# A change to a kernel

A Trainium2 kernel in Tile. Each change is traced through the code before it is run; then its result is given, and at the end why.

## The inputs

From the reference program:

~~~python
D_MODEL = 1024
BATCH = 1
SEQ = 1024
DEPTH = 1
MEM_LEN = 256
N_MLSTM_HEADS = 4
MLSTM_HEAD_DIM = 128
MLSTM_WIDTH = N_MLSTM_HEADS * MLSTM_HEAD_DIM
CONV_WIDTH = 4
MLSTM_CHUNK = 128
N_DIFF_HEADS = 4
DIFF_QK_DIM = 64
DIFF_V_DIM = 2 * DIFF_QK_DIM
DIFF_WIDTH = N_DIFF_HEADS * DIFF_V_DIM
Q_BLOCK = 128
N_MEM_HEADS = 4
MEM_HEAD_DIM = 128
MEM_WIDTH = N_MEM_HEADS * MEM_HEAD_DIM
MIX_WIDTH = MLSTM_WIDTH + DIFF_WIDTH + MEM_WIDTH
IN_WIDTHS = (MLSTM_WIDTH, MLSTM_WIDTH, MLSTM_WIDTH,
             2 * N_DIFF_HEADS * DIFF_QK_DIM, 2 * N_DIFF_HEADS * DIFF_QK_DIM, DIFF_WIDTH, DIFF_WIDTH,
             MEM_WIDTH, MEM_WIDTH)
IN_WIDTH = 4608
NORM_EPS = 1e-6
kernel_name = 'hybrid_mlstm_diffattn_memxattn'
_first_inputs = setup_inputs
_narrow_inputs = setup_inputs
~~~

The reference program's inputs, by name, type and shape:

~~~text
x: float32 [1, 1024, 1024]
mem: float32 [1, 256, 1024]
norm_g: float32 [1, 1024]
w_in: float32 [1, 1024, 4608]
conv_w: float32 [1, 4, 512]
conv_b: float32 [1, 512]
wq_m: float32 [1, 4, 128, 128]
wk_m: float32 [1, 4, 128, 128]
wv_m: float32 [1, 4, 128, 128]
w_if: float32 [1, 1536, 8]
b_if: float32 [1, 8]
mnorm_g: float32 [1, 512]
skip_m: float32 [1, 512]
lam_q1: float32 [1, 64]
lam_k1: float32 [1, 64]
lam_q2: float32 [1, 64]
lam_k2: float32 [1, 64]
dnorm_g: float32 [1, 512]
mem_norm_g: float32 [1, 1024]
w_mem_kv: float32 [1, 1024, 1024]
w_out: float32 [1, 1536, 1024]
final_g: float32 [1024]
~~~

## The kernel

This version passes the check below.

~~~python
from contextlib import ExitStack
import concourse.bass as bass
import concourse.tile as tile
from concourse import mybir
from concourse.masks import make_identity
from concourse._compat import with_exitstack
F32 = mybir.dt.float32
F32R = mybir.dt.float32r
BF16 = mybir.dt.bfloat16
AF = mybir.ActivationFunctionType
ALU = mybir.AluOpType
AX = mybir.AxisListType
P = 128
S = 1024
D = 1024
NB = 8
H = 4
EPS = 1e-6
NEG = -1.0e30
LAM_INIT = 0.2
CS = float(P) ** -0.5
POOL_LO = ("wkm0", "wkm1")
BUFS = {"h": 16, "w": 8, "g": 7, "qk": 11, "vd": 4, "p": 4, "pT": 2, "od": 2}
WIDE = ("qk", "od")
C_XM, C_OM, C_ZM, C_QD, C_KD, C_VD, C_ZD, C_QC, C_ZC = [512 * i for i in range(9)]
@with_exitstack
def hybrid_layer(ctx: ExitStack, tc: tile.TileContext, x, mem, norm_g, w_in, conv_w, conv_b, wq_m, wk_m,
                 wv_m, w_if, b_if, mnorm_g, skip_m, lam_q1, lam_k1, lam_q2, lam_k2, dnorm_g, mem_norm_g,
                 w_mem_kv, w_out, final_g, out):
    nc = tc.nc
    act, dve, pool, pe = nc.scalar, nc.vector, nc.gpsimd, nc.tensor
    load = nc.sync.dma_start
    store = nc.sync.dma_start
    x, mem, w_in, w_mem_kv, w_out, out = x[0], mem[0], w_in[0], w_mem_kv[0], w_out[0], out[0]
    cst = ctx.enter_context(tc.tile_pool(name="cst", bufs=1))
    sm = ctx.enter_context(tc.tile_pool(name="sm", bufs=3))
    ps = ctx.enter_context(tc.tile_pool(name="ps", bufs=2, space=bass.MemoryType.PSUM))
    dr = ctx.enter_context(tc.tile_pool(name="dr", bufs=1, space=bass.MemoryType.DRAM))
    big = ctx.enter_context(tc.tile_pool(name="big", bufs=1))
    def slot(tag, name, dt=F32, n=1024):
        tile_ = big.tile([P, max(n, 1032) if tag in WIDE else n], dt, tag=tag, bufs=BUFS[tag], name=name)
        return tile_[:, :n] if tag in WIDE else tile_
    def half(name):
        return slot("g", name, n=512)
    def pj(name):
        return ps.tile([P, 512], F32, tag="pj", name=name)
    def po(name):
        return ps.tile([P, 512], F32, tag="o", name=name)
    def pbig(name):
        return ps.tile([P, 1024], F32, tag="s", name=name)
    act.preload_act_table_set("natural_log_exp_and_others")
    ident = cst.tile([P, P], F32, name="ident")
    make_identity(nc, ident)
    identb = cst.tile([P, P], BF16, name="identb")
    dve.tensor_copy(out=identb, in_=ident)
    maskb = cst.tile([P, P], BF16, name="maskb")
    dve.memset(maskb, 0.0)
    pool.affine_select(out=maskb, in_=maskb, pattern=[[-1, P]], compare_op=ALU.is_ge, fill=NEG, base=0,
                       channel_multiplier=1)
    mhalf = cst.tile([P, 8], F32, name="mhalf")
    dve.memset(mhalf, -0.5)
    def rsqrt_mean(dst, ssq, n, width, tag):
        t = sm.tile([P, 8], F32, tag="rs", name=f"rs_{tag}")
        dve.tensor_scalar(out=t[:, :width], in0=ssq, scalar1=1.0 / n, scalar2=EPS, op0=ALU.mult, op1=ALU.add)
        pool.tensor_tensor(out=dst, in0=t[:, :width], in1=mhalf[:, :width], op=ALU.pow)
    def split(dst_hi, dst_lo, src):
        act.activation(dst_hi, src, AF.Copy)
        dve.tensor_tensor(out=dst_lo, in0=src, in1=dst_hi.bitcast(F32), op=ALU.subtract)
    def split_w(hi, lo, raw, lo_eng=None):
        pool.tensor_scalar(out=hi, in0=raw, scalar1=1.0, scalar2=0.0, op0=ALU.mult, op1=ALU.add)
        (lo_eng or dve).tensor_tensor(out=lo, in0=raw, in1=hi.bitcast(F32), op=ALU.subtract)
    def sigmoid(dst, src, tmp):
        act.activation(tmp, src, AF.Exp, scale=-1.0)
        act.activation(tmp, tmp, AF.Ln, bias=1.0)
        act.activation(dst, tmp, AF.Exp, scale=-1.0)
    stream, raws = [], {}
    def plan_w(src, c0, tag, wide=False, wtag="w", rtag="w"):
        v = src.rearrange("(k p) c -> p k c", p=P)
        for g in range(2 if wide else 1):
            ap = v[:, 4 * g:4 * g + 4, c0:c0 + 256] if wide else v[:, :, c0:c0 + P]
            stream.append((f"{tag}{g}" if wide else tag, ap, 4 if wide else 8, wtag, rtag))
    for h in range(H):
        plan_w(w_mem_kv, h * P, f"wkm{h}")
    for cg in range(2):
        plan_w(w_mem_kv, 512 + 256 * cg, f"wvm{cg}", True, "qk")
    for h in range(H):
        plan_w(w_in, C_QC + h * P, f"wqc{h}")
        plan_w(w_in, C_ZC + h * P, f"wzc{h}")
    for cg in range(2):
        plan_w(w_in, C_VD + 256 * cg, f"wvd{cg}", True)
    for h in range(H):
        for c0, n_, hh in ((C_QD, "wqd", h), (C_KD, "wkd", h), (C_ZD, "wzd", h - 1)):
            if hh >= 0:
                plan_w(w_in, c0 + hh * P, f"{n_}{hh}")
    plan_w(w_in, C_OM, "wom0", True)
    plan_w(w_in, C_ZD + 3 * P, "wzd3")
    for h in range(H):
        plan_w(w_in, C_XM + h * P, f"wxm{h}")
    plan_w(w_in, C_OM + 256, "wom1", True)
    for h in range(H):
        plan_w(w_in, C_ZM + h * P, f"wzm{h}", False, "w", "w" if h < 3 else "vd")
    def fetch_w(n):
        while len(raws) < min(n, len(stream)):
            tag, ap, kk, _, rtag = stream[len(raws)]
            raw = raws[tag] = slot(rtag, f"{tag}r")
            load(out=raw.rearrange("p (k c) -> p k c", k=kk), in_=ap)
    def load_w(tag):
        i = [e[0] for e in stream].index(tag)
        fetch_w(i + 1 + (tag != "wzc1"))
        kk, wtag = stream[i][2:4]
        hi, lo = [slot(wtag, f"{tag}{part}", F32R) for part in range(2)]
        split_w(hi, lo, raws[tag], pool if tag in POOL_LO else None)
        return [v.rearrange("p (k c) -> p k c", k=kk) for v in (hi, lo)]
    def load_w256(tag):
        return [load_w(f"{tag}{g}") for g in range(2)]
    def hT_ap(t, k, part, c0, n):
        return hT[t, k // 2, part][:, k % 2, c0:c0 + n]
    def proj_T(w, t, tag):
        acc = pj(tag)
        n = 0
        for k in range(8):
            for wp, hp in ((0, 0), (0, 1), (1, 0)):
                pe.matmul(acc, lhsT=w[wp][:, k, :], rhs=hT_ap(t, k, hp, 0, 512), start=n == 0, stop=n == 23)
                n += 1
        return acc
    def proj_N(w2, b, tag):
        acc = pj(tag)[:, :256]
        n = 0
        for k in range(8):
            for hp, wp in ((0, 0), (0, 1), (1, 0)):
                pe.matmul(acc, lhsT=hT_ap(b // 4, k, hp, (b % 4) * P, P), rhs=w2[k // 4][wp][:, k % 4, :],
                          start=n == 0, stop=n == 23)
                n += 1
        return acc
    Y = dr.tile([NB, P, 8, P], F32, name="Yd")
    def store_y(kt, t, ap):
        store(out=Y[4 * t:4 * t + 4, :, kt, :].rearrange("b p s -> p b s"),
              in_=ap.rearrange("p (b s) -> p b s", b=4))
    def norm_transpose(src, blocks, g_, tag, sink):
        gbc, gsrc = g_
        for b in blocks:
            xt = slot("p", f"{tag}x{b}")
            load(out=xt, in_=src[b * P:(b + 1) * P, :])
            if b == 0 and gsrc is not None:
                load(out=gbc, in_=gsrc[0].partition_broadcast(P))
            xn = slot("pT", f"{tag}n{b}")
            ssq = sm.tile([P, 1], F32, tag="ssq", name=f"{tag}ssq{b}")
            act.activation(xn, xt, AF.Square, accum_out=ssq)
            rstd = sm.tile([P, 1], F32, tag="rstd", name=f"{tag}rstd{b}")
            rsqrt_mean(rstd, ssq, D, 1, f"{tag}{b}")
            dve.scalar_tensor_tensor(out=xn, in0=xt, scalar=rstd, in1=gbc, op0=ALU.mult, op1=ALU.mult)
            pt = pbig(f"{tag}pt{b}")
            for k in range(8):
                pe.transpose(out=pt[:, k * P:(k + 1) * P], in_=xn[:, k * P:(k + 1) * P], identity=ident)
            for k0, kk, dhi, dlo in sink(b):
                split(dhi, dlo, pt[:, k0 * P:(k0 + kk) * P].rearrange("p (k t) -> p k t", k=kk))
    mT = [[slot("vd", f"mT{g}{part}", F32R).rearrange("p (k m) -> p k m", k=4) for part in range(2)]
          for g in range(2)]
    hT = {}
    for t in range(2):
        for kp in range(4):
            for part in range(2):
                hT[t, kp, part] = slot("h", f"hT{t}{kp}{part}", F32R).rearrange("p (k t) -> p k t", k=2)
    def m_sink(b):
        return [[4 * g, 4] + [mT[g][part][:, :, b * P:(b + 1) * P] for part in range(2)] for g in range(2)]
    def x_sink(b):
        c = slice((b % 4) * P, (b % 4 + 1) * P)
        return [[2 * kp, 2] + [hT[b // 4, kp, part][:, :, c] for part in range(2)] for kp in range(4)]
    mgbc = slot("qk", "mgbc")
    gbc = slot("od", "gbc")
    norm_transpose(mem, range(2), (mgbc, mem_norm_g), "m", m_sink)
    kmh = slot("qk", "kmh", F32R).rearrange("p (h m) -> p h m", h=H)
    kml = slot("qk", "kml", F32R).rearrange("p (h m) -> p h m", h=H)
    vm = slot("qk", "vm").rearrange("p (b c) -> p b c", b=2)
    def km_head(h):
        w = load_w(f"wkm{h}")
        acc = pj(f"km{h}")[:, :256]
        n = 0
        for k in range(8):
            for wp, mp_ in ((0, 0), (0, 1), (1, 0)):
                pe.matmul(acc, lhsT=w[wp][:, k, :], rhs=mT[k // 4][mp_][:, k % 4, :], start=n == 0, stop=n == 23)
                n += 1
        split(kmh[:, h, :], kml[:, h, :], acc)
    def vm_cols(cg):
        w2 = load_w256(f"wvm{cg}")
        for b in range(2):
            acc = pj(f"vm{cg}{b}")[:, :256]
            n = 0
            for k in range(8):
                for mp_, wp in ((0, 0), (0, 1), (1, 0)):
                    pe.matmul(acc, lhsT=mT[k // 4][mp_][:, k % 4, b * P:(b + 1) * P],
                              rhs=w2[k // 4][wp][:, k % 4, :], start=n == 0, stop=n == 23)
                    n += 1
            act.activation(vm[:, b, cg * 256:(cg + 1) * 256], acc, AF.Copy)
    wcomb = cst.tile([P, 64], F32, name="wcomb")
    def gate_weights():
        wif = sm.tile([P, 12, 8], F32, tag="wif", bufs=1, name="wif")
        load(out=wif, in_=w_if[0].rearrange("(g p) c -> p g c", p=P))
        wsrc, wt = slot("p", "wsrc"), slot("pT", "wt")
        pc = po("wcp")
        for g, src in enumerate((wq_m, wk_m, wv_m)):
            half_ = slice((g % 2) * 512, (g % 2) * 512 + 512)
            raw, wT = wsrc[:, half_], wt[:, half_]
            load(out=raw.rearrange("p (h e) -> p h e", h=H), in_=src[0].rearrange("h d e -> d h e"))
            pt = po(f"wtp{g}")
            for h in range(H):
                pe.transpose(out=pt[:, h * P:(h + 1) * P], in_=raw[:, h * P:(h + 1) * P], identity=ident)
            act.activation(wT, pt, AF.Copy)
            if g == 1:
                for h in range(H):
                    for i in range(2):
                        pe.matmul(pc[:, h * 8:h * 8 + 8], lhsT=wt[:, i * 512 + h * P:i * 512 + (h + 1) * P],
                                  rhs=wif[:, 4 * i + h, :], start=i == 0, stop=i == 1)
        for h in range(H):
            pe.matmul(pc[:, 32 + h * 8:40 + h * 8], lhsT=wt[:, h * P:(h + 1) * P], rhs=wif[:, 8 + h, :], start=True,
                      stop=True)
        dve.tensor_copy(out=wcomb, in_=pc[:, :64])
    qc, szc = {}, {}
    wc_ = {}
    def cross_weights(h):
        qc[h] = slot("qk", f"qch{h}", F32R), slot("qk", f"qcl{h}", F32R)
        szc[h] = slot("od", f"szc{h}", n=1032)[:, :1024]
        wc_[h] = load_w(f"wqc{h}"), load_w(f"wzc{h}")
    def cross_proj(h, t):
        (qh, ql), sz = qc[h], szc[h]
        c = slice(t * 512, t * 512 + 512)
        split(qh[:, c], ql[:, c], proj_T(wc_[h][0], t, f"qc{h}{t}"))
        acc = proj_T(wc_[h][1], t, f"zc{h}{t}")
        sigmoid(sz[:, c], acc, sz[:, c])
        dve.tensor_tensor(out=sz[:, c], in0=acc, in1=sz[:, c], op=ALU.mult)
    def cross_core(h, t):
        (qh, ql), sz = qc[h], szc[h]
        sc = pbig(f"sc{h}{t}").rearrange("p (b m) -> p b m", b=4)
        for b in range(4):
            tok = slice((4 * t + b) * P, (4 * t + b + 1) * P)
            for n, (a_, b_) in enumerate(((qh, kmh), (qh, kml), (ql, kmh))):
                pe.matmul(sc[:, b, :], lhsT=a_[:, tok], rhs=b_[:, h, :], start=n == 0, stop=n == 2)
        nb = sm.tile([P, 4], F32, tag="cnb", name=f"cnb{h}{t}")
        dve.tensor_reduce(out=nb, in_=sc, op=ALU.max, axis=AX.X)
        dve.tensor_scalar(out=nb, in0=nb, scalar1=-CS, scalar2=None, op0=ALU.mult)
        pr = slot("p", f"cp{h}{t}").rearrange("p (b m) -> p b m", b=4)
        sums = sm.tile([P, 4], F32, tag="csum", name=f"csum{h}{t}")
        for b in range(4):
            act.activation(pr[:, b, :], sc[:, b, :], AF.Exp, scale=CS, bias=nb[:, b:b + 1],
                           accum_out=sums[:, b:b + 1])
        dve.reciprocal(out=sums, in_=sums)
        for b in range(4):
            pool.tensor_scalar(out=pr[:, b, :], in0=pr[:, b, :], scalar1=sums[:, b:b + 1], scalar2=0.0,
                               op0=ALU.mult, op1=ALU.add)
        pT = [slot(t_, f"cpT{t_}{h}{t}", F32R).rearrange("p (m s) -> p m s", m=2) for t_ in ("p", "pT")]
        for m in range(2):
            pt = po(f"cpt{h}{t}{m}")
            for b in range(4):
                pe.transpose(out=pt[:, b * P:(b + 1) * P], in_=pr[:, b, m * P:(m + 1) * P], identity=ident)
            split(pT[0][:, m, :], pT[1][:, m, :], pt)
        acc = po(f"oc{h}{t}")
        for m in range(2):
            for n, (a_, b_) in enumerate(((vmh, 0), (vml, 0), (vmh, 1))):
                pe.matmul(acc, lhsT=a_[:, m, h * P:(h + 1) * P], rhs=pT[b_][:, m, :], start=m == 0 and n == 0,
                          stop=m == 1 and n == 2)
        c = slice(t * 512, t * 512 + 512)
        dve.tensor_tensor(out=sz[:, c], in0=acc, in1=sz[:, c], op=ALU.mult)
        store_y(4 + h, t, sz[:, c])
    def x_block(b):
        norm_transpose(x, (b,), (gbc, norm_g if b == 0 else None), "x", x_sink)
    km_head(0)
    km_head(1)
    x_block(0)
    km_head(2)
    x_block(1)
    km_head(3)
    x_block(2)
    vm_cols(0)
    x_block(3)
    vm_cols(1)
    cross_weights(0)
    x_block(4)
    cross_proj(0, 0)
    x_block(5)
    cross_weights(1)
    x_block(6)
    cross_proj(1, 0)
    x_block(7)
    vmh = slot("qk", "vmh", F32R).rearrange("p (b c) -> p b c", b=2)
    vml = slot("qk", "vml", F32R).rearrange("p (b c) -> p b c", b=2)
    split_w(vmh, vml, vm, pool)
    mn = cst.tile([P, H], F32, name="mn")
    sk = cst.tile([P, H], F32, name="sk")
    cb = cst.tile([P, H], F32, name="cb")
    cw = cst.tile([P, 4, H], F32, name="cw")
    bif = cst.tile([P, 8], F32, name="bif")
    load(out=mn, in_=mnorm_g[0].rearrange("(h p) -> p h", p=P))
    load(out=sk, in_=skip_m[0].rearrange("(h p) -> p h", p=P))
    load(out=cb, in_=conv_b[0].rearrange("(h p) -> p h", p=P))
    for k in range(4):
        load(out=cw[:, k, :], in_=conv_w[0][k].rearrange("(h p) -> p h", p=P))
    load(out=bif, in_=b_if[0].partition_broadcast(P))
    dnc = cst.tile([P, H], F32, name="dnc")
    load(out=dnc, in_=dnorm_g[0].rearrange("(h p) -> p h", p=P))
    dve.tensor_scalar(out=dnc, in0=dnc, scalar1=1.0 - LAM_INIT, scalar2=None, op0=ALU.mult)
    lamt = slot("p", "lamt")
    lamv = lamt[:, :256].rearrange("p (i e) -> p i e", i=4)
    for i, v in enumerate((lam_q1, lam_k1, lam_q2, lam_k2)):
        load(out=lamv[:, i, :], in_=v[0].partition_broadcast(P))
    nlam = cst.tile([P, 1], F32, name="nlam")
    lt = lamt[:, 256:384].rearrange("p (i e) -> p i e", i=2)
    ls = cst.tile([P, 2], F32, name="ls")
    for i in range(2):
        dve.tensor_tensor(out=lt[:, i, :], in0=lamv[:, 2 * i, :], in1=lamv[:, 2 * i + 1, :], op=ALU.mult)
    dve.tensor_reduce(out=ls, in_=lt, op=ALU.add, axis=AX.X)
    act.activation(ls, ls, AF.Exp)
    dve.tensor_tensor(out=nlam, in0=ls[:, 1:2], in1=ls[:, 0:1], op=ALU.subtract)
    dve.tensor_scalar(out=nlam, in0=nlam, scalar1=LAM_INIT, scalar2=None, op0=ALU.subtract)
    gate_weights()
    cross_proj(0, 1)
    cross_proj(1, 1)
    for h in range(H):
        if h > 1:
            cross_weights(h)
            for t in range(2):
                cross_proj(h, t)
        if h == H - 1:
            wvd0 = load_w256("wvd0")
        for t in range(2):
            cross_core(h, t)
    lo64, hi64 = slice(0, 64), slice(64, 128)
    QA, KA, KB, od_, ssq_, zg = {}, {}, {}, {}, {}, {}
    def diff_proj(h):
        w = load_w(f"wqd{h}")
        q = QA[h] = [slot("qk", f"QA{h}{m}", F32R) for m in range(2)]
        for t in range(2):
            c = slice(t * 512, t * 512 + 512)
            acc = proj_T(w, t, f"qd{h}{t}")
            for m, src, oth in ((0, lo64, hi64), (1, hi64, lo64)):
                act.activation(q[m][src, c], acc[src], AF.Copy)
                dve.tensor_tensor(out=q[m][oth, c], in0=acc[src], in1=q[m][src, c].bitcast(F32), op=ALU.subtract)
        w = load_w(f"wkd{h}")
        ka = KA[h] = [slot("qk", f"KA{h}{m}", F32R) for m in range(2)]
        kb = KB[h] = slot("qk", f"KB{h}", F32R)
        for t in range(2):
            c = slice(t * 512, t * 512 + 512)
            acc = proj_T(w, t, f"kd{h}{t}")
            for m, src, oth in ((0, lo64, hi64), (1, hi64, lo64)):
                for dst in (src, oth):
                    act.activation(ka[m][dst, c], acc[src], AF.Copy)
                dve.tensor_tensor(out=kb[src, c], in0=acc[src], in1=ka[m][src, c].bitcast(F32), op=ALU.subtract)
    def diff_block(h, j):
        if h not in od_:
            od_[h] = slot("od", f"od{h}", n=1032)[:, :1024].rearrange("p (b c) -> p b c", b=NB)
            ssq_[h] = sm.tile([P, NB], F32, tag="dssq", name=f"dssq{h}")
        od, ssq = od_[h], ssq_[h]
        n = (j + 1) * P
        nb = sm.tile([P, 2], F32, tag="dnb", name=f"dnb{h}{j}")
        sums = sm.tile([P, 2], F32, tag="dsum", name=f"dsum{h}{j}")
        pp = []
        for m in range(2):
            sc = pbig(f"ds{h}{j}{m}")
            lhs = QA[h][m][:, j * P:(j + 1) * P]
            hi = (lo64, hi64)[m]
            for c0 in range(0, n, 512):
                w_ = min(512, n - c0)
                last = c0 + w_ == n
                pe.matmul(sc[:, c0:c0 + w_], lhsT=lhs, rhs=KA[h][m][:, c0:c0 + w_], start=True, stop=False)
                pe.matmul(sc[:, c0:c0 + w_], lhsT=lhs[hi], rhs=KB[h][hi, c0:c0 + w_], start=False, stop=not last)
                if last:
                    pe.matmul(sc[:, n - P:n], lhsT=identb, rhs=maskb, start=False, stop=True)
            dve.tensor_reduce(out=nb[:, m:m + 1], in_=sc[:, :n], op=ALU.max, axis=AX.X)
            dve.tensor_scalar(out=nb[:, m:m + 1], in0=nb[:, m:m + 1], scalar1=-0.125, scalar2=None, op0=ALU.mult)
            p_ = slot("p", f"dp{h}{j}{m}")
            act.activation(p_[:, :n], sc[:, :n], AF.Exp, scale=0.125, bias=nb[:, m:m + 1], accum_out=sums[:, m:m + 1])
            pp.append(p_)
        dve.reciprocal(out=sums, in_=sums)
        dve.tensor_tensor(out=sums[:, 1:2], in0=sums[:, 1:2], in1=nlam, op=ALU.mult)
        pool.tensor_scalar(out=pp[1][:, :n], in0=pp[1][:, :n], scalar1=sums[:, 1:2], scalar2=0.0, op0=ALU.mult,
                           op1=ALU.add)
        dve.scalar_tensor_tensor(out=pp[0][:, :n], in0=pp[0][:, :n], scalar=sums[:, 0:1], in1=pp[1][:, :n],
                                 op0=ALU.mult, op1=ALU.add)
        pT = slot("pT", f"dpT{h}{j}")
        for g in range(0, j + 1, 4):
            cnt = min(4, j + 1 - g)
            pt = po(f"dpt{h}{j}{g}")
            for i in range(cnt):
                pe.transpose(out=pt[:, i * P:(i + 1) * P], in_=pp[0][:, (g + i) * P:(g + i + 1) * P], identity=ident)
            if g:
                dve.tensor_copy(out=pT[:, g * P:(g + cnt) * P], in_=pt[:, :cnt * P])
            else:
                act.activation(pT[:, g * P:(g + cnt) * P], pt[:, :cnt * P], AF.Copy)
        acc = po(f"dov{h}{j}")[:, :P]
        for i in range(j + 1):
            pe.matmul(acc, lhsT=pT[:, i * P:(i + 1) * P], rhs=vd[h][:, i, :], start=i == 0, stop=i == j)
        dve.tensor_copy(out=od[:, j, :], in_=acc)
        sq = sm.tile([P, P], F32, tag="dsq", name=f"dsq{h}{j}", bufs=2)
        act.activation(sq, acc, AF.Square, accum_out=ssq[:, j:j + 1])
    def diff_z(h):
        w = load_w(f"wzd{h}")
        for t in range(2):
            acc = proj_T(w, t, f"zd{h}{t}")
            sg = zg[h, t] = half(f"szd{h}{t}")
            sigmoid(sg, acc, sg)
            dve.scalar_tensor_tensor(out=sg, in0=acc, scalar=dnc[:, h:h + 1], in1=sg, op0=ALU.mult, op1=ALU.mult)
    def diff_finish(h):
        od = od_[h]
        rstd = sm.tile([P, NB], F32, tag="drstd", name=f"drstd{h}")
        rsqrt_mean(rstd, ssq_[h], P, NB, f"d{h}")
        for j in range(NB):
            pool.tensor_scalar(out=od[:, j, :], in0=od[:, j, :], scalar1=rstd[:, j:j + 1], scalar2=0.0,
                               op0=ALU.mult, op1=ALU.add)
        for t in range(2):
            sg = zg[h, t]
            pt = po(f"dot{h}{t}")
            for i in range(4):
                pe.transpose(out=pt[:, i * P:(i + 1) * P], in_=od[:, 4 * t + i, :], identity=ident)
            dve.tensor_tensor(out=sg, in0=pt, in1=sg, op=ALU.mult)
            store_y(h, t, sg)
    vd = [slot("vd", f"vd{h}").rearrange("p (b c) -> p b c", b=NB) for h in range(H)]
    def vd_cols(cg, w2=None):
        w2 = w2 or load_w256(f"wvd{cg}")
        for b in range(NB):
            acc = proj_N(w2, b, f"vd{cg}{b}")
            act.activation(vd[2 * cg][:, b, :], acc[:, :P], AF.Copy)
            dve.tensor_copy(out=vd[2 * cg + 1][:, b, :], in_=acc[:, P:])
    vd_cols(0, wvd0)
    vd_cols(1)
    diff_proj(0)
    SOd = [dr.tile([P, 512], F32, name=f"SOd{b}") for b in range(NB)]
    def om_cols(cg):
        w2 = load_w256(f"wom{cg}")
        for b in range(NB):
            acc = proj_N(w2, b, f"om{cg}{b}")
            so = half(f"so{cg}{b}")[:, :256]
            sigmoid(so, acc, so)
            store(out=SOd[b][:, cg * 256:(cg + 1) * 256], in_=so)
    for h in range(H):
        for i, j in enumerate((0, 7, 1, 6, 2, 5, 3, 4)):
            diff_block(h, j)
            if h and i == 2:
                diff_finish(h - 1)
        if h + 1 < H:
            diff_proj(h + 1)
        diff_z(h)
        if h == 2:
            om_cols(0)
    xm, xcv = [], []
    for h in range(H):
        xm.append(slot("qk" if h < 3 else "vd", f"xm{h}"))
        xcv.append(slot("qk" if h < 3 else "vd", f"xcv{h}"))
    wkm, wvm, wqs = slot("qk", "wkm"), slot("qk", "wvm"), slot("qk", "wqs")
    wkc = wkm[:, :544].rearrange("p (h e) -> p h e", h=H)
    wvc = wvm[:, :544].rearrange("p (h e) -> p h e", h=H)
    wq = wqs[:, :512].rearrange("p (h e) -> p h e", h=H)
    SG = wqs[:, 512:].rearrange("p (b k c) -> p b k c", b=NB, k=8)
    def mlstm_weights():
        load(out=wq, in_=wq_m[0].rearrange("h d e -> d h e"))
        load(out=wkc[:, :, :P], in_=wk_m[0].rearrange("h d e -> d h e"))
        load(out=wvc[:, :, :P], in_=wv_m[0].rearrange("h d e -> d h e"))
        for i, dst in enumerate((wkc, wvc)):
            pool.tensor_scalar(out=dst[:, :, P:], in0=wcomb[:, 32 * i:32 * i + 32].rearrange("p (h c) -> p h c", h=H),
                               scalar1=1.0, scalar2=0.0, op0=ALU.mult, op1=ALU.add)
    QKd = dr.tile([NB, P, 2, H, P], F32, name="QKd")
    SKd = dr.tile([NB, P, H, P], F32, name="SKd")
    KVd = dr.tile([NB, P, 1024], F32, name="KVd")
    SZd = [dr.tile([4, P, 512], F32, name=f"SZd{t}") for t in range(2)]
    def xm_proj(h):
        w = load_w(f"wxm{h}")
        for t in range(2):
            act.activation(xm[h][:, t * 512:(t + 1) * 512], proj_T(w, t, f"xm{h}{t}"), AF.Copy)
        xc = xcv[h]
        act.activation(xc, xm[h], AF.Identity, scale=cw[:, 3, h:h + 1], bias=cb[:, h:h + 1])
        for k in range(3):
            d = 3 - k
            dve.scalar_tensor_tensor(out=xc[:, d:], in0=xm[h][:, :S - d], scalar=cw[:, k, h:h + 1], in1=xc[:, d:],
                                     op0=ALU.mult, op1=ALU.add)
        sg = slot("p", f"xsg{h}")
        sigmoid(sg, xc, sg)
        dve.tensor_tensor(out=xc, in0=xc, in1=sg, op=ALU.mult)
    def qk_head(h):
        xh, xl = slot("qk", f"xh{h}", F32R), slot("qk", f"xl{h}", F32R)
        split(xh, xl, xcv[h])
        for t in range(2):
            c = slice(t * 512, t * 512 + 512)
            tmp = slot("pT" if t else "qk", f"qkt{h}{t}")[:, :1024]
            for i in range(2):
                acc = po(f"qk{h}{t}{i}")
                for n, (a_, b_) in enumerate(((0, xh), (0, xl), (1, xh))):
                    pe.matmul(acc, lhsT=wqk[a_][:, i, h, :], rhs=b_[:, c], start=n == 0, stop=n == 2)
                act.activation(tmp[:, i * 512:(i + 1) * 512], acc, AF.Copy, scale=1.0 if i else CS)
            for i in range(2):
                store(out=QKd[4 * t:4 * t + 4, :, i, h, :].rearrange("b p s -> p b s"),
                      in_=tmp[:, i * 512:(i + 1) * 512].rearrange("p (b s) -> p b s", b=4))
        tmp = slot("od", f"skx{h}", n=1032)[:, :1024]
        pool.tensor_scalar(out=tmp, in0=xcv[h], scalar1=sk[:, h:h + 1], scalar2=0.0, op0=ALU.mult, op1=ALU.add)
        store(out=SKd[:, :, h, :].rearrange("b p s -> p b s"), in_=tmp.rearrange("p (b s) -> p b s", b=NB))
    def kv_block(b):
        tok = slice(b * P, (b + 1) * P)
        kv = slot("od", f"kv{b}")
        v4 = kv[:, 512:].rearrange("p (g h c) -> p g h c", g=2, h=2)
        sgv = SG[:, b].rearrange("p (s g h) c -> p s g h c", s=2, g=2)
        pk = [po(f"ka{b}{g}")[:, :272].rearrange("p (h c) -> p h c", h=2) for g in range(2)]
        pv = pbig(f"vb{b}")
        for h in range(H):
            pe.matmul(pk[h // 2][:, h % 2, :], lhsT=xcv[h][:, tok], rhs=wkc[:, h, :], start=True, stop=True)
        for h in range(H):
            o = (h // 2) * 512 + (h % 2) * 136
            pe.matmul(pv[:, o:o + 136], lhsT=xm[h][:, tok], rhs=wvc[:, h, :], start=True, stop=True)
        vb = pv.rearrange("p (g r) -> p g r", g=2)[:, :, :272].rearrange("p g (h c) -> p g h c", h=2)
        for g in range(2):
            act.activation(kv[:, g * 256:(g + 1) * 256].rearrange("p (h c) -> p h c", h=2), pk[g][:, :, :P], AF.Copy)
            dve.tensor_copy(out=sgv[:, 0, g], in_=pk[g][:, :, P:])
        dve.tensor_copy(out=v4, in_=vb[:, :, :, :P])
        dve.tensor_copy(out=sgv[:, 1], in_=vb[:, :, :, P:])
        store(out=KVd[b], in_=kv)
    RBd = dr.tile([2, H, S], F32, name="RBd")
    DCd = dr.tile([H, NB], F32, name="DCd")
    dec = cst.tile([P, H, NB], F32, name="dec")
    colA = cst.tile([P, NB, H], F32, name="colA")
    colW = cst.tile([P, NB, H], F32, name="colW")
    colE = cst.tile([P, NB, H], F32, name="colE")
    def gates():
        G = cst.tile([P, NB, 8], F32, name="G")
        dve.tensor_reduce(out=G, in_=SG.rearrange("p b k c -> p b c k"), op=ALU.add, axis=AX.X)
        dve.tensor_tensor(out=G, in0=G, in1=bif.unsqueeze(1).broadcast_to([P, NB, 8]), op=ALU.add)
        LF = cst.tile([P, NB, H], F32, name="LF")
        L2 = cst.tile([P, NB, H], F32, name="L2")
        act.activation(L2, G[:, :, 4:], AF.Abs)
        act.activation(L2, L2, AF.Exp, scale=-1.0)
        act.activation(L2, L2, AF.Ln, bias=1.0)
        dve.tensor_scalar(out=LF, in0=G[:, :, 4:], scalar1=0.0, scalar2=None, op0=ALU.min)
        dve.tensor_tensor(out=LF, in0=LF, in1=L2, op=ALU.subtract)
        pf, pi = pbig("pf"), pbig("pi")
        for b in range(NB):
            pe.transpose(out=pf[0:H, b * P:(b + 1) * P], in_=LF[:, b, :], identity=ident)
        for b in range(NB):
            pe.transpose(out=pi[0:H, b * P:(b + 1) * P], in_=G[:, b, 0:H], identity=ident)
        rb, rA = slot("vd", "rb"), slot("vd", "rA")
        rM, rd = slot("p", "rM"), slot("p", "rd")
        rneg, rint = slot("p", "rneg"), slot("p", "rint")
        cs_ = slot("pT", "cs")
        rows = lambda a: a[0:H]
        chk = lambda a: a[0:H].rearrange("p (b s) -> p b s", b=NB)
        pool.memset(rows(rd), 1.0)
        pool.memset(chk(rd)[:, :, 0:1], 0.0)
        pool.memset(cs_[0:96], 0.0)
        pool.memset(rows(rneg), 0.0)
        dve.tensor_tensor_scan(out=rows(rb), data0=rows(rd), data1=pf[0:H], initial=0.0, op0=ALU.mult, op1=ALU.add)
        dve.tensor_tensor(out=rows(rA), in0=pi[0:H], in1=rows(rb), op=ALU.subtract)
        act.activation(chk(rneg)[:, 1:, 0], chk(rb)[:, :NB - 1, P - 1], AF.Copy)
        dve.tensor_tensor_scan(out=rows(rM), data0=rows(rneg), data1=rows(rA), initial=0.0, op0=ALU.add, op1=ALU.max)
        mp = cst.tile([H, NB], F32, name="mp")
        pool.memset(mp, 0.0)
        dve.tensor_tensor(out=mp[:, 1:], in0=chk(rb)[:, :NB - 1, P - 1], in1=chk(rM)[:, :NB - 1, P - 1], op=ALU.add)
        dve.tensor_tensor(out=chk(rint), in0=mp.unsqueeze(2).broadcast_to([H, NB, P]), in1=chk(rM), op=ALU.subtract)
        act.activation(rows(rint), rows(rint), AF.Exp)
        act.activation(rows(rd), rows(rM), AF.Copy, scale=-1.0)
        store(out=RBd[0], in_=rows(rd))
        store(out=RBd[1], in_=rows(rint))
        decr = cst.tile([H, NB], F32, name="decr")
        dve.tensor_copy(out=decr, in_=chk(rint)[:, :, P - 1])
        store(out=DCd, in_=decr)
        load(out=dec, in_=DCd.partition_broadcast(P))
        act.activation(cs_[0:H], rows(rA), AF.Copy)
        dve.tensor_tensor(out=cs_[32:32 + H].rearrange("p (b s) -> p b s", b=NB), in0=chk(rA),
                          in1=chk(rM)[:, :, P - 1:P].broadcast_to([H, NB, P]), op=ALU.subtract)
        dve.tensor_tensor(out=cs_[64:64 + H], in0=rows(rb), in1=rows(rM), op=ALU.add)
        pcol = pbig("pcol")
        for b in range(NB):
            pe.transpose(out=pcol[:, b * P:b * P + 96], in_=cs_[0:96, b * P:(b + 1) * P], identity=ident[0:96, 0:96])
        pcv = pcol.rearrange("p (b s) -> p b s", b=NB)
        dve.tensor_copy(out=colA, in_=pcv[:, :, 0:H])
        act.activation(colW, pcv[:, :, 32:32 + H], AF.Exp)
        act.activation(colE, pcv[:, :, 64:64 + H], AF.Exp, scale=-1.0)
    wqk = []
    def split_wqk():
        wqk.extend(slot("qk", f"wqk{part}", F32R).rearrange("p (i h e) -> p i h e", i=2, h=H) for part in range(2))
        for i, src in enumerate((wq, wkc[:, :, :P])):
            split_w(wqk[0][:, i], wqk[1][:, i], src)
    mlstm_weights()
    for h in range(H):
        xm_proj(h)
    diff_finish(H - 1)
    for b in range(NB):
        kv_block(b)
    split_wqk()
    qk_head(0)
    gates()
    for h in range(1, H):
        qk_head(h)
    om_cols(1)
    wzm = [load_w(f"wzm{h}") for h in range(H)]
    def zm_half(t):
        for h in range(H):
            acc = proj_T(wzm[h], t, f"zm{h}{t}")
            sg = half(f"szm{h}{t}")
            sigmoid(sg, acc, sg)
            dve.tensor_tensor(out=sg, in0=acc, in1=sg, op=ALU.mult)
            store(out=SZd[t][:, :, h * P:(h + 1) * P].rearrange("b p s -> p b s"),
                  in_=sg.rearrange("p (b s) -> p b s", b=4))
    fg = slot("p", "fg")
    load(out=fg, in_=final_g.partition_broadcast(P))
    hs = lambda a, h, o=0, n=P, st=P: a[:, o + h * st:o + h * st + n]
    ymr_ = {}
    ct_ = {-1: None}
    uu, sk_, soz_ = {}, {}, {}
    def chunk(c):
        tok = slice(c * P, (c + 1) * P)
        kv = slot("qk", f"kvc{c}", n=1032)
        v1 = kv[:, 512:].rearrange("p (h s) -> p h s", h=H)
        load(out=kv[:, :512], in_=KVd[c, :, :512])
        load(out=v1[:, :, :P], in_=KVd[c, :, 512:].rearrange("p (h s) -> p h s", h=H))
        pool.memset(v1[:, :, P:], 1.0)
        t1 = slot("qk", f"t1{c}")
        load(out=t1, in_=QKd[c].rearrange("p g h s -> p (g h s)"))
        rbc = slot("qk", f"rbc{c}")
        for g in range(2):
            load(out=rbc[:, g * 512:(g + 1) * 512].rearrange("p (h s) -> p h s", h=H),
                 in_=RBd[g, :, tok].partition_broadcast(P))
        wc_ = slot("od", f"wc{c}", n=1032)
        t2 = t3 = rbc
        pS = po(f"pS{c}")
        for h in range(H):
            pe.matmul(hs(pS, h), lhsT=hs(t1, h, 512), rhs=hs(t1, h), start=True, stop=True)
        for h in range(H):
            dve.tensor_scalar(out=hs(t3, h), in0=hs(rbc, h), scalar1=colA[:, c, h:h + 1], scalar2=None, op0=ALU.add)
        pool.affine_select(out=t3[:, :512].rearrange("p (h s) -> p h s", h=H),
                           in_=t3[:, :512].rearrange("p (h s) -> p h s", h=H), pattern=[[0, H], [1, P]],
                           compare_op=ALU.is_ge, fill=NEG, base=0, channel_multiplier=-1)
        act.activation(t3[:, :512], t3[:, :512], AF.Exp)
        dve.tensor_tensor(out=t2[:, :512], in0=pS, in1=t3[:, :512], op=ALU.mult)
        dve.tensor_tensor(out=t2[:, 512:], in0=t1[:, :512], in1=t2[:, 512:], op=ALU.mult)
        wav = wc_[:, :516].rearrange("p (h s) -> p h s", h=H)
        for h in range(H):
            pool.tensor_scalar(out=wav[:, h, :], in0=hs(kv, h, 512, 129, 130), scalar1=colW[:, c, h:h + 1],
                               scalar2=0.0, op0=ALU.mult, op1=ALU.add)
        ct = ct_[c - 1]
        two = lambda a: [a[:, g * 512:g * 512 + 260].rearrange("p (h s) -> p h s", h=2) for g in range(2)]
        pn = two(pbig(f"pn{c}"))
        for h in range(H):
            o = pn[h // 2][:, h % 2, :129]
            if c:
                pe.matmul(o, lhsT=hs(t2, h, 512), rhs=ct[:, h, :], start=True, stop=False)
            pe.matmul(o, lhsT=hs(t2, h), rhs=hs(kv, h, 512, 129, 130), start=c == 0, stop=True)
        if c < NB - 1:
            pu = two(pbig(f"pu{c}"))
            for h in range(H):
                pe.matmul(pu[h // 2][:, h % 2, :129], lhsT=hs(kv, h), rhs=wav[:, h, :], start=True, stop=True)
            cn = ct_[c] = wc_[:, 516:].rearrange("p (h s) -> p h s", h=H)
            if c == 0:
                for g in range(2):
                    dve.tensor_copy(out=cn[:, 2 * g:2 * g + 2, :], in_=pu[g][:, :, :129])
            else:
                for h in range(H):
                    dve.scalar_tensor_tensor(out=cn[:, h, :], in0=ct[:, h, :], scalar=dec[:, h, c:c + 1],
                                             in1=pu[h // 2][:, h % 2, :129], op0=ALU.mult, op1=ALU.add)
        r = sm.tile([P, 2, 2], F32, tag="mr", name=f"mr{c}")
        for g in range(2):
            act.activation(r[:, g], pn[g][:, :, 128], AF.Abs)
        r4 = r.rearrange("p g h -> p (g h)")
        dve.tensor_tensor(out=r4, in0=r4, in1=colE[:, c, :], op=ALU.max)
        dve.reciprocal(out=r4, in_=r4)
        uu[c] = t1
        u = t1[:, :512]
        for h in range(H):
            act.activation(hs(u, h), pn[h // 2][:, h % 2, :P], AF.Copy, scale=r4[:, h:h + 1])
    def chunk_out(c):
        u, ym = uu[c][:, :512], uu[c][:, 512:]
        soz = slot("qk", f"soz{c}")
        load(out=soz[:, :512], in_=SOd[c])
        load(out=soz[:, 512:], in_=SZd[c // 4][c % 4])
        skx = half(f"skc{c}")
        load(out=skx, in_=SKd[c].rearrange("p h s -> p (h s)"))
        dve.tensor_tensor(out=u, in0=u, in1=soz[:, :512], op=ALU.mult)
        mv = sm.tile([P, H, 2], F32, tag="mv", name=f"mv{c}")
        for h in range(H):
            st = sm.tile([P, 6], F32, tag="bst", name=f"bst{c}{h}")
            dve.bn_stats(out=st, in_=hs(u, h))
            dve.bn_aggr(out=mv[:, h, :], in_=st)
        rst = sm.tile([P, H], F32, tag="mrs", name=f"mrs{c}")
        dve.tensor_scalar(out=rst, in0=mv[:, :, 1], scalar1=EPS, scalar2=None, op0=ALU.add)
        pool.tensor_tensor(out=rst, in0=rst, in1=mhalf[:, :H], op=ALU.pow)
        for h in range(H):
            dve.tensor_scalar(out=hs(u, h), in0=hs(u, h), scalar1=mv[:, h, 0:1], scalar2=rst[:, h:h + 1], op0=ALU.subtract,
                              op1=ALU.mult)
        pt = po(f"mt{c}")
        for h in range(H):
            pe.transpose(out=hs(pt, h), in_=hs(u, h), identity=ident)
        for h in range(H):
            dve.scalar_tensor_tensor(out=hs(ym, h), in0=hs(pt, h), scalar=mn[:, h:h + 1], in1=hs(skx, h),
                                     op0=ALU.mult, op1=ALU.add)
        dve.tensor_tensor(out=ym, in0=ym, in1=soz[:, 512:], op=ALU.mult)
        ymr = ymr_[c] = slot("pT", f"ymr{c}", F32R)
        split(ymr[:, :512], ymr[:, 512:], ym)
    wo = {}
    KORD = (2, 3, 4, 5, 0, 1)
    def load_wo(kps):
        wov = w_out.rearrange("(k p) c -> p k c", p=P)
        for kp in kps:
            for nh in range(2):
                raw = slot("p", f"wor{kp}{nh}")
                load(out=raw.rearrange("p (k c) -> p k c", k=2),
                     in_=wov[:, 2 * kp:2 * kp + 2, nh * 512:(nh + 1) * 512])
                for part in range(2):
                    wo[kp, nh, part] = slot("w" if kp > 3 else "h", f"wo{kp}{nh}{part}", F32R)
                hi, lo = wo[kp, nh, 0], wo[kp, nh, 1]
                act.activation(hi, raw, AF.Copy)
                (pool if nh else dve).tensor_tensor(out=lo, in0=raw, in1=hi.bitcast(F32), op=ALU.subtract)
    yp_ = {}
    def out_prefetch(c):
        yr = slot("p", f"yr{c}")
        load(out=yr, in_=Y[c].rearrange("p k s -> p (k s)"))
        yh, yl = yp_[c] = slot("vd", f"yh{c}", F32R), slot("vd", f"yl{c}", F32R)
        split(yh, yl, yr)
    def out_block(c):
        (yh, yl), ymr = yp_[c], ymr_[c]
        xr = slot("qk", f"xr{c}")
        load(out=xr, in_=x[c * P:(c + 1) * P, :])
        fs = sm.tile([P, 2], F32, tag="fssq", name=f"fssq{c}")
        accs = [pj(f"op{c}{nh}") for nh in range(2)]
        def products(nh, kps, c0=0, n_=512):
            for kp in kps:
                for k in (2 * kp, 2 * kp + 1):
                    yp = [hs(ymr, k), hs(ymr, k, 512)] if k < 4 else [hs(yh, k - 4), hs(yl, k - 4)]
                    o = (k % 2) * 512 + c0
                    for n, (a_, b_) in enumerate(((0, 0), (0, 1), (1, 0))):
                        pe.matmul(accs[nh][:, c0:c0 + n_], lhsT=yp[a_], rhs=wo[kp, nh, b_][:, o:o + n_],
                                  start=k == 2 * KORD[0] and n == 0, stop=k == 2 * KORD[-1] + 1 and n == 2)
        fr = sm.tile([P, 1], F32, tag="rstd", name=f"frstd{c}")
        if c == NB - 1:
            xg = slot("qk", f"xg{c}")
            fs3 = sm.tile([P, 4], F32, tag="fssq3", name="fssq3", bufs=1)
            accs.append(po("op72"))
            for i, (nh, c0, n_) in enumerate(((0, 0, 512), (1, 0, 256), (1, 256, 256))):
                if i == 2:
                    accs[1] = accs[2]
                products(nh, KORD, c0, n_)
                acc = accs[nh][:, c0:c0 + n_]
                cs = slice(nh * 512 + c0, nh * 512 + c0 + n_)
                dve.tensor_tensor(out=xr[:, cs], in0=acc, in1=xr[:, cs], op=ALU.add)
                act.activation(acc, xr[:, cs], AF.Square, accum_out=fs3[:, i:i + 1])
                dve.tensor_tensor(out=xg[:, cs], in0=xr[:, cs], in1=fg[:, cs], op=ALU.mult)
            dve.tensor_reduce(out=fr, in_=fs3[:, :3], op=ALU.add, axis=AX.X)
            rsqrt_mean(fr, fr, D, 1, f"f{c}")
            act.activation(xr[:, :512], xg[:, :512], AF.Copy, scale=fr)
            store(out=out[c * P:(c + 1) * P, :512], in_=xr[:, :512])
            dve.tensor_scalar(out=xr[:, 512:], in0=xg[:, 512:], scalar1=fr, scalar2=None, op0=ALU.mult)
            nc.scalar.dma_start(out=out[c * P:(c + 1) * P, 512:], in_=xr[:, 512:])
            return
        for kps, nhs in (((KORD[:4], (0, 1)), (KORD[4:], (0, 1))) if c == 0 else ((KORD, (0,)), (KORD, (1,)))):
            for nh in nhs:
                products(nh, kps)
        for nh in range(2):
            acc = accs[nh]
            cs = slice(nh * 512, (nh + 1) * 512)
            dve.tensor_tensor(out=xr[:, cs], in0=acc, in1=xr[:, cs], op=ALU.add)
            act.activation(acc, xr[:, cs], AF.Square, accum_out=fs[:, nh:nh + 1])
        dve.tensor_tensor(out=fr, in0=fs[:, 0:1], in1=fs[:, 1:2], op=ALU.add)
        rsqrt_mean(fr, fr, D, 1, f"f{c}")
        for nh in range(2):
            cs = slice(nh * 512, (nh + 1) * 512)
            dve.scalar_tensor_tensor(out=xr[:, cs], in0=xr[:, cs], scalar=fr, in1=fg[:, cs], op0=ALU.mult, op1=ALU.mult)
            store(out=out[c * P:(c + 1) * P, cs], in_=xr[:, cs])
    chunk(0)
    chunk(1)
    zm_half(0)
    chunk_out(0)
    load_wo(KORD[:2])
    zm_half(1)
    load_wo(KORD[2:3])
    out_prefetch(0)
    load_wo(KORD[3:5])
    chunk(2)
    load_wo(KORD[5:])
    chunk_out(1)
    out_prefetch(1)
    for c in range(NB):
        if 0 < c and c + 2 < NB:
            chunk(c + 2)
        if 0 < c < NB - 1:
            chunk_out(c + 1)
        if 1 < c + 1 < NB:
            out_prefetch(c + 1)
        out_block(c)
_INS = ['x', 'mem', 'norm_g', 'w_in', 'conv_w', 'conv_b', 'wq_m', 'wk_m', 'wv_m', 'w_if', 'b_if', 'mnorm_g', 'skip_m',
        'lam_q1', 'lam_k1', 'lam_q2', 'lam_k2', 'dnorm_g', 'mem_norm_g', 'w_mem_kv', 'w_out', 'final_g']
_OUTS = [((1, 1024, 1024), 'float32')]
def kernel(**inputs):
    import numpy as _np
    import concourse.bacc as _bacc
    import concourse.tile as _tile
    from concourse import mybir as _mybir
    from concourse.bass_utils import run_bass_kernel_spmd as _run
    nc = _bacc.Bacc("TRN2", target_bir_lowering=False, num_devices=1)
    arrays, args = {}, []
    for name in _INS:
        a = _np.ascontiguousarray(inputs[name])
        arrays[f"in_{name}_dram"] = a
        args.append(nc.dram_tensor(f"in_{name}_dram", a.shape, _mybir.dt.from_np(a.dtype), kind="ExternalInput").ap())
    for i, (shape, dtype) in enumerate(_OUTS):
        dt = _mybir.dt.from_np(_np.dtype(dtype))
        args.append(nc.dram_tensor(f"out_{i}_dram", shape, dt, kind="ExternalOutput").ap())
    with _tile.TileContext(nc, schedule_with_timeline_sim=True) as tc:
        hybrid_layer(tc, *args)
    r = _run(nc, [arrays], core_ids=[0])
    got = tuple(r.results[0][f"out_{i}_dram"] for i in range(len(_OUTS)))
    return got[0]
~~~

## The check

Each version is built for the chip and then run in the instruction-level simulator with its race detector on. The run must end, and the outputs must be finite and agree with the reference within bounds. A version can fail by a data race, a semaphore race, a deadlock, NaN or inf, wrong values, a read of memory that it has not written, or a refusal by the build. The simulator fills memory that was never written with NaN and refuses most reads of bytes that still belong to an earlier tile. Tile gives a tile its slot at its first write; tiles of one tag take their slots in the order in which the code first writes them, while other ready work may be reordered; a deadlock over slots is found when the kernel is built. The race detector takes semaphore waits and drains, with what follows from them, as order. Queue order serves between TensorE's matmuls and transposes, except in the row-tile case below; on another engine it does not order a compute instruction's write after an earlier compute instruction's read, whatever the distance. It also counts as data races, when nothing orders them, two engines on one PSUM bank and 32-partition quadrant, reads included; two matmuls from different row tiles of one tiling mode into one bank and quadrant; and two Pool instructions in which different Q7 cores both read or both write the same 16 partitions, the cores being counted from each operand's start partition. A wait on an engine's compute instruction covers its earlier compute instructions. Most reads of SBUF or PSUM bytes last written under another tensor's name are refused, padding included.

## Change 1, to the kernel above

~~~diff
--- before.py
+++ after.py
@@ -20,7 +20,7 @@
 LAM_INIT = 0.2
 CS = float(P) ** -0.5
 POOL_LO = ("wkm0", "wkm1")
-BUFS = {"h": 16, "w": 8, "g": 7, "qk": 11, "vd": 4, "p": 4, "pT": 2, "od": 2}
+BUFS = {"h": 16, "w": 7, "g": 7, "qk": 12, "vd": 4, "p": 4, "pT": 2, "od": 2}
 WIDE = ("qk", "od")
 C_XM, C_OM, C_ZM, C_QD, C_KD, C_VD, C_ZD, C_QC, C_ZC = [512 * i for i in range(9)]
 @with_exitstack
@@ -108,7 +108,7 @@
         i = [e[0] for e in stream].index(tag)
         fetch_w(i + 1 + (tag != "wzc1"))
         kk, wtag = stream[i][2:4]
-        hi, lo = [slot(wtag, f"{tag}{part}", F32R) for part in range(2)]
+        hi, lo = [slot("qk" if part and tag == "wzm3" else wtag, f"{tag}{part}", F32R) for part in range(2)]
         split_w(hi, lo, raws[tag], pool if tag in POOL_LO else None)
         return [v.rearrange("p (k c) -> p k c", k=kk) for v in (hi, lo)]
     def load_w256(tag):
@@ -336,14 +336,16 @@
                 dve.tensor_tensor(out=q[m][oth, c], in0=acc[src], in1=q[m][src, c].bitcast(F32), op=ALU.subtract)
         w = load_w(f"wkd{h}")
         ka = KA[h] = [slot("qk", f"KA{h}{m}", F32R) for m in range(2)]
-        kb = KB[h] = slot("qk", f"KB{h}", F32R)
+        kb = KB[h] = [slot("qk", f"KB{h}{m}", F32R) for m in range(2)]
         for t in range(2):
             c = slice(t * 512, t * 512 + 512)
             acc = proj_T(w, t, f"kd{h}{t}")
             for m, src, oth in ((0, lo64, hi64), (1, hi64, lo64)):
                 for dst in (src, oth):
                     act.activation(ka[m][dst, c], acc[src], AF.Copy)
-                dve.tensor_tensor(out=kb[src, c], in0=acc[src], in1=ka[m][src, c].bitcast(F32), op=ALU.subtract)
+                for dst in (src, oth):
+                    dve.tensor_tensor(out=kb[m][dst, c], in0=acc[src], in1=ka[m][src, c].bitcast(F32),
+                                      op=ALU.subtract)
     def diff_block(h, j):
         if h not in od_:
             od_[h] = slot("od", f"od{h}", n=1032)[:, :1024].rearrange("p (b c) -> p b c", b=NB)
@@ -356,12 +358,11 @@
         for m in range(2):
             sc = pbig(f"ds{h}{j}{m}")
             lhs = QA[h][m][:, j * P:(j + 1) * P]
-            hi = (lo64, hi64)[m]
             for c0 in range(0, n, 512):
                 w_ = min(512, n - c0)
                 last = c0 + w_ == n
                 pe.matmul(sc[:, c0:c0 + w_], lhsT=lhs, rhs=KA[h][m][:, c0:c0 + w_], start=True, stop=False)
-                pe.matmul(sc[:, c0:c0 + w_], lhsT=lhs[hi], rhs=KB[h][hi, c0:c0 + w_], start=False, stop=not last)
+                pe.matmul(sc[:, c0:c0 + w_], lhsT=lhs, rhs=KB[h][m][:, c0:c0 + w_], start=False, stop=not last)
                 if last:
                     pe.matmul(sc[:, n - P:n], lhsT=identb, rhs=maskb, start=False, stop=True)
             dve.tensor_reduce(out=nb[:, m:m + 1], in_=sc[:, :n], op=ALU.max, axis=AX.X)
@@ -698,7 +699,8 @@
                 load(out=raw.rearrange("p (k c) -> p k c", k=2),
                      in_=wov[:, 2 * kp:2 * kp + 2, nh * 512:(nh + 1) * 512])
                 for part in range(2):
-                    wo[kp, nh, part] = slot("w" if kp > 3 else "h", f"wo{kp}{nh}{part}", F32R)
+                    tag = "qk" if (kp, nh, part) == (5, 1, 1) else "w" if kp > 3 else "h"
+                    wo[kp, nh, part] = slot(tag, f"wo{kp}{nh}{part}", F32R)
                 hi, lo = wo[kp, nh, 0], wo[kp, nh, 1]
                 act.activation(hi, raw, AF.Copy)
                 (pool if nh else dve).tensor_tensor(out=lo, in0=raw, in1=hi.bitcast(F32), op=ALU.subtract)
~~~

### Trace

1. The hunks in order.
   - `BUFS`: tag "w" goes from 8 to 7 slots, and "qk" from 11 to 12.
   - `load_w`: the low part of `wzm3` moves from "w" to "qk".
   - `diff_proj`: `KB[h]` becomes two "qk" tiles, each written on both 64-partition halves.
   - `diff_block`: the second score matmul contracts all 128 partitions and reads `KB[h][m]`.
   - `load_wo`: `wo[5, 1, 1]` moves from "w" to "qk".

2. SBUF space in bytes per partition. The `big` pool holds h 65536, w 28672, g 14336, qk 12*4128 = 49536, vd 16384, p 16384, pT 8192 and od 8256, which is 207296. `cst`, rounded to 32 bytes per tile, comes to 2688. `sm` has fourteen small tags at 96 bytes (1344), plus wif 384, dsq 1024 and fssq3 32, which is 2784. The total is 212768, against about 208 KiB usable as the Trainium skill's SBUF page gives it. The growth is 32 bytes and little remains, so it fits if tiles are padded to 32 bytes.

3. `diff_proj`, the new writes. `dve.tensor_tensor(out=kb[m][dst, c], in0=acc[src], in1=ka[m][src, c]...)` has one PSUM input and one SBUF input, so it never has two SBUF inputs in different quadrants. The output may start at partition 64 while the inputs start at 0, which is the form the QA line uses. For m = 0, t = 0, rows 0-63 and 64-127 of columns 0-511 are written. With t = 1 and m = 1, every byte of both tiles is written before `diff_block` reads it.

4. `diff_block` values. `lhs` holds q_hi on `src` and q_lo on the other half, and `KA[h][m]` holds k_hi on both. The first product gives q_hi·k_hi + q_lo·k_hi. The new second one gives q_hi·k_lo + q_lo·k_lo. The last term is a correct extra term, previously dropped. Flags stay `start=True` then `start=False` over the same columns. Both matmuls use the full row range, so no row-tile conflict arises.

5. "qk" in the diff phase. A head holds QA 2 + KA 2 + KB 2 = 6 tiles. `diff_proj(h + 1)` may run while head h is read, giving 12 of 12. If it has to wait, head h's blocks need no later "qk" tile, so it only waits.

6. "w" at the end. `wzm` holds hi and lo for heads 0-2 (6) and hi for head 3, which is 7. The raw of head 3 is in "vd". While `wzm2` lo is taken, the live set is z0 and z1 pairs, z2 raw, z2 hi and z2 lo, which is 7. The z2 raw is then released and z3 hi takes its slot. It fits exactly. For `wom1` the peak is wom10 pair, wom11 raw, z0 raw and wom11 pair, which is 6.

7. "w" in the cross phase. Could 7 be too few there? The order of first writes is as follows.
   - `cross_weights(0)`: wqc0 hi, lo; wzc0 hi, lo (with raws one ahead).
   - `cross_weights(1)`: `load_w("wqc1")` fetches wzc1r, then takes wqc1 hi, lo. `load_w("wzc1")` prefetches nothing and takes hi, lo.
   
   The last readers of the four wc_[0] tiles are in `cross_proj(0, 1)`, and those of wc_[1] are in `cross_proj(1, 1)`. Both calls come after `x_block(7)` and `gate_weights()`.

8. Counting at wzc1. Live are wqc0 pair, wzc0 pair, wqc1 pair and wzc1r, which is 7. Hi is the eighth and lo the ninth. The passing code has 8 slots, so nine disagrees with the constant and must be resolved. `proj_T` starts with `wp, hp = (0, 0)`, so the first write of the pj tile `zc10` needs only wzc1 hi. That hi fits in 8 slots. With `zc10` begun in one pj slot and `qc10` evacuated from the other, `qc01` may take its slot, since other ready work may be reordered. Its 24 matmuls finish and release wqc0 hi and lo, and wzc1 lo then gets a slot. So 8 is enough, with nothing to spare.

9. The same point with 7 slots. wqc0 (2) + wzc0 (2) + wqc1 (2) + wzc1r (1) fill all seven, so wzc1 hi must wait. Can any of the seven be released first?
   - wzc1r is released only after `pool.tensor_scalar(out=hi, in0=raw...)` and the lo subtraction, both of which need the slots being waited for.
   - wqc0 is released after `proj_T` for `qc01`, whose accumulator is a "pj" tile.
   - wzc0 is released after `zc01`, and wqc1 after `qc11`, which are also "pj".
   
   The pj order is qc00, zc00, qc10, zc10, qc01, zc01, qc11, zc11. `zc10` must have its first write before `qc01`, and that write has `lhsT=w[0][:, 0, :]`, which is wzc1 hi. So wzc1 hi waits for wqc0's release, which waits for qc01, which waits for zc10, which waits for wzc1 hi. The cycle closes.

10. Could wzc1r arrive later and leave room? It is first written before wqc1 hi (`fetch_w(i + 1 + ...)` in `load_w("wqc1")`), and hi itself reads it. It must be resident when hi is written. Even ignoring order, hi needs 6 held tiles + raw + hi = 8 slots. No ordering within the tag helps.

11. The remaining place is `load_wo`. `wo[5, 0, 0]`, `wo[5, 0, 1]`, `wo[5, 1, 0]` and the four tiles of kp 4 make 7 in "w", and the eighth goes to "qk". It stays there to the end, leaving 11 for chunks, as before. Nothing fails there.

12. Weighing. The arithmetic of the split keys is sound, space fits, and the late users of "w" were fitted to seven. The early cross phase was not: `wzc1` hi needs an eighth slot before any of the seven can be released. This holds on every schedule that keeps first-write order within "pj" and "w". The forecast is a slot deadlock found when the kernel is built, before any value is computed.

Verdict before the run: it deadlocks (chance of passing: 4 in 100).

### Result

The version deadlocked.

~~~text
DeadlockException: Deadlock detected!
Tile wqc11_660 (needed by I-662, InstTensorTensor from kernel.py::71) is waiting for a slot of tag 'w' of pool 'big' (bufs=7); all of that tag's slots are held by wqc00_534, wqc01_535, wqc10_659, wqc1r_538, wzc00_540, wzc01_541, wzc1r_657.
If the tiles on a line above must be live at the same time, raise bufs= for their tag or give some of them another tag.
  line 801, in kernel: with _tile.TileContext(nc, schedule_with_timeline_sim=True) as tc:
~~~

## Trying a fix

Step 9 found the cycle, one tile late: beside the pairs of wqc0 and wzc0 stand wqc10, wqc1r and wzc1r, so wqc11 is already the eighth in 7. `BUFS` set it off; eight "w" slots no longer fit. Both low parts of head 1 need "qk" slots.

~~~diff
--- before.py
+++ after.py
@@ -109,5 +109,6 @@
         fetch_w(i + 1 + (tag != "wzc1"))
         kk, wtag = stream[i][2:4]
-        hi, lo = [slot("qk" if part and tag == "wzm3" else wtag, f"{tag}{part}", F32R) for part in range(2)]
+        hi, lo = [slot("qk" if part and tag in ("wqc1", "wzc1", "wzm3") else wtag, f"{tag}{part}", F32R)
+                  for part in range(2)]
         split_w(hi, lo, raws[tag], pool if tag in POOL_LO else None)
         return [v.rearrange("p (k c) -> p k c", k=kk) for v in (hi, lo)]
~~~

At wqc1 hi, "w" holds seven; the raw then frees its slot for wzc1 hi, seven again, so no projection waits for a later one. In "qk", kmh, kml, vm, two query pairs, the two moved parts, vmh and vml make 11 of 12; with vm gone and head 2's queries, 12. Space is unchanged. The remaining risk is a fault in the diff or final phase that the early deadlock hid; the counts there close, so passing is likely. Chance of passing: 85 in 100.

The patched version passed the check.

The pass confirms that the slot cycle is gone; the patched version was not run on a chip. The patch cures the fault and keeps the whole change, but ties up two "qk" slots until `cross_proj(1, 1)`. "Both low parts of head 1 need "qk" slots" is stronger than the code shows: with only `wqc1` lo moved, `wzc1` hi makes seven, and `wzc1` lo could wait for `qc01`, as in step 8. No run tested that.

## Why change 1 failed

The check's text gives the rule: tiles of one tag take their slots in the order of first writes, and a wait that no release can end is found at the build. A raw tile keeps its slot until its last reader, here the subtraction that writes `wqc11`, so that tile could not wait for its own raw. The other six could not leave either: `qc10` needs `wqc11` before it can finish with `wqc10`; `wzc1r` is read first for `wzc1` hi, which stands behind `wqc11` in "w"; and the last readers of the `wqc0` and `wzc0` pairs fill `qc01` and `zc01`, which stand in "pj" behind `zc10`, whose first write needs that same `wzc1` hi. Before the change, the eighth "w" slot took the low part and let the raw leave.

On a chip. The build stops while the instructions are being ordered, so no program exists and nothing reaches a chip.

The trace in hindsight. The forecast was right, and steps 7 to 9 found the phase, the tag and the "pj" cycle. Step 9 is false in "wqc0 (2) + wzc0 (2) + wqc1 (2) + wzc1r (1) fill all seven, so wzc1 hi must wait": the seventh is `wqc1r`, and `wqc1` lo is the tile that waits. Step 12 repeats this in "`wzc1` hi needs an eighth slot". The patched version's pass agrees with the claims that the space fits, that the new `KB` products are right and that the late users of "w" and "qk" find their slots; it does not prove the sum of 212768 bytes itself.

To carry over. When a tag loses a slot, count every phase that uses it at each first write, with the current raw and the prefetched raw included until their last reader, and then ask of each tile that holds a slot whether its last reader can run without the tile that waits; for a weight tile, follow which accumulator tiles stand before the one that this reader fills.
